# A change to a kernel

A Trainium2 kernel in raw Bass. Each change is traced through the code before it is run; then its result is given, and at the end why.

## The inputs

From the reference program:

~~~python
D_MODEL = 2048
BATCH = 1
SEQ = 256
DEPTH = 1
GRID_W = 64
CTX_LEN = 256
EPS = 1e-6
N_BRANCH = 3
N_MOD = 6
N_HEADS = 16
N_KV_HEADS = 4
HEAD_DIM = 128
GROUP = N_HEADS // N_KV_HEADS
ROPE_PAIRS = HEAD_DIM // 4
ROPE_THETA = 10000.0
Q_BLOCK = 128
Q_WIDTH = N_HEADS * HEAD_DIM
KV_WIDTH = N_KV_HEADS * HEAD_DIM
LRU_WIDTH = D_MODEL
LRU_BLOCKS = 16
LRU_BLOCK = LRU_WIDTH // LRU_BLOCKS
LRU_CONV = 4
LRU_C = 8.0
SC_WIDTH = D_MODEL
SC_CONV = 3
PEER_HEADS = 8
PEER_NKEYS = 128
PEER_EXPERTS = PEER_NKEYS * PEER_NKEYS
PEER_QDIM = 256
PEER_TOPK = 16
PEER_BLOCK = 64
IN_SPLITS = (Q_WIDTH, KV_WIDTH, KV_WIDTH, LRU_WIDTH, LRU_WIDTH, SC_WIDTH, SC_WIDTH, SC_WIDTH, N_BRANCH * D_MODEL)
IN_WIDTH = Q_WIDTH + 2 * KV_WIDTH + 2 * LRU_WIDTH + 3 * SC_WIDTH + N_BRANCH * D_MODEL
kernel_name = 'hybrid_dit_gqa_rglru_shortconv_peer'
~~~

The reference program's inputs, by name, type and shape:

~~~text
x: float32 [1, 256, 2048]
c: float32 [1, 2048]
ctx: float32 [1, 256, 2048]
c_ctx: float32 [2048]
w_mod: float32 [1, 2048, 12288]
b_mod: float32 [1, 12288]
norm_mix: float32 [1, 2048]
norm_ffn: float32 [1, 2048]
w_in: float32 [1, 2048, 19456]
q_norm: float32 [1, 128]
k_norm: float32 [1, 128]
lru_conv_w: float32 [1, 4, 2048]
lru_conv_b: float32 [1, 2048]
lru_wa: float32 [1, 2, 16, 128, 128]
lru_ba: float32 [1, 2, 2048]
lru_wx: float32 [1, 2, 16, 128, 128]
lru_bx: float32 [1, 2, 2048]
lru_lambda: float32 [1, 2, 2048]
sc_conv_w: float32 [1, 3, 2048]
sc_conv_b: float32 [1, 2048]
w_o_attn: float32 [1, 2048, 2048]
w_o_lru: float32 [1, 2048, 2048]
w_o_sc: float32 [1, 2048, 2048]
w_out: float32 [1, 2048, 2048]
peer_wq: float32 [1, 2048, 2048]
peer_k1: float32 [1, 8, 128, 128]
peer_k2: float32 [1, 8, 128, 128]
peer_u: float32 [1, 16384, 2048]
peer_v: float32 [1, 16384, 2048]
~~~

## The kernel

This version passes the check below. Parts that the changes do not touch are left out, as marked.

~~~python
import numpy as np
import concourse.bass as bass
from concourse import mybir
from contextlib import ExitStack
F32 = mybir.dt.float32
F32R = mybir.dt.float32r
U32 = mybir.dt.uint32
ALU = mybir.AluOpType
ACT = mybir.ActivationFunctionType
AX = mybir.AxisListType
P = 128
D = 2048
KT = D // P
T = 256
CW = 256
HK = KT // 2
NCH = D // CW
HEADS, KVH, HD = 16, 4, 128
GRID_W = 64
ROPE_PAIRS = HD // 4
EPS = 1e-6
LRU_TAPS, SC_TAPS = 4, 3
PH, NKEYS, TOPK = 8, 128, 16
EXPERTS = NKEYS * NKEYS
RING = 4
PIECE = HK // 2
SPLITS = 4
AHEAD = 5
TINY = 1e-30
LOW = -3.0e38
GELU_A, GELU_S = 0.044715, 2.0 * (2.0 / np.pi) ** 0.5
SCALE = float(HD) ** -0.5
MOD_H = 2 * 2 * NCH
LRU0 = MOD_H
OUT0 = LRU0 + 4 * NCH
KV0 = OUT0 + 4 * NCH
Q0 = KV0 + 8
OUT1 = Q0 + 2 * NCH
SC0 = OUT1 + 4 * NCH
OUT2 = SC0 + 6 * NCH
WO0 = OUT2 + 4 * NCH
WQ0 = WO0 + 2 * NCH
HALVES = WQ0 + 2 * PH
MT = 4 * D // P
PCOLS, _at = {}, 0
for _name, _n in (("c", 2 * KT), ("b_mod", 2 * KT), ("norm_mix", KT), ("q_norm", 1), ("k_norm", 1),
                  ("lru_w", LRU_TAPS * KT), ("lru_b", KT), ("ba", 2 * KT), ("bx", 2 * KT), ("lam", 2 * KT),
                  ("sc_w", SC_TAPS * KT), ("sc_b", KT)):
    PCOLS[_name] = (_at, _n)
    _at += _n
PW = _at
CC = {"ident": (0, P), "rot": (P, P), "cos": (2 * P, T), "sin": (2 * P + T, T), "iota": (2 * P + 2 * T, TOPK)}
CCW = 2 * P + 2 * T + TOPK
class Steps:
    def __init__(self, sem, names, primed=False):
        self.sem, self.names, self.ahead, self.next = sem, list(names), len(names) if primed else 0, 0
        assert len(set(self.names)) == len(self.names)
    def inc(self, name):
        assert self.names[self.next % len(self.names)] == name, (name, self.names[self.next % len(self.names)])
        self.next += 1
        return self.sem, 1
    def at(self, i, name):
        return self.sem, i * len(self.names) + (self.ahead + self.names.index(name) + 1)
ARENA = 212800
def build(nc, a_stream, a_params, a_consts, a_x, a_ctx, a_gates, a_crow, a_wmod, a_bmod, a_gffn, a_keys, a_u, a_v, out):
    ctx = ExitStack()
    with ctx:
        m_dram = nc.dram_tensor("m_rows", [4, D], F32, kind="Internal").ap()
        m_flat = m_dram.rearrange("r (c n) -> (r c) n", n=P)
        x2_dram = nc.dram_tensor("x2_rows", [2, P, D], F32, kind="Internal").ap()
        def sem(name):
            return ctx.enter_context(nc.semaphore(name))
        OFF = -(-nc.sbuf_base // 32) * 32
        ctx.enter_context(nc.sbuf_tensor("arena", [P, ARENA // 4 + 8], F32))
        def sb(name, offset, shape, dt=F32):
            size = int(np.prod(shape[1:])) * 4
            assert offset % 32 == 0 and offset + size <= ARENA, (name, offset, size)
            return nc.alloc_sbuf_tensor_at(name, shape, dt, offset=OFF + offset)
        HB = HK * CW * 4
        W = [sb(f"w{s}", s * HB, [P, HK, CW]) for s in range(RING)]
        R_SPLIT = RING * HB
# ... lines 82 to 92 stand in the diff
        y = sb("y", R_Y, [P, KT, T])
        R_E = 180224
        R_C = 204800
        par = sb("par", R_C, [P, PW])
        con = sb("con", R_C + 1312, [P, CCW])
        R_D = R_C + 1312 + CCW * 4
        ones = sb("ones", R_D, [P, P])
        sT = sb("sT", R_D + 512, [P, KT, 2])
        mcol = sb("mcol", R_D + 640, [P, 2 * KT, 2])
        cof = sb("cof", R_D + 896, [P, 2, 2 * KT])
        tiny = sb("tiny", R_D + 1152, [P, 2])
        def pc(name, i=0, n=1):
            return par[:, PCOLS[name][0] + i:PCOLS[name][0] + i + n]
        ident = con[:, 0:P]
        rotm = con[:, P:2 * P]
        cosT = con[:, 2 * P:2 * P + T]
        sinT = con[:, 2 * P + T:2 * P + 2 * T]
        iota = con[:, 2 * P + 2 * T:CCW]
        xs = sb("xs", R_BR, [P, 4, D])
        xT = sb("xT", R_Y, [P, KT, 4 * P])
        junk = sb("junk", R_SPLIT, [P, D])
        ssq = sb("ssq", R_SPLIT + 8192, [P, 4])
        rin0 = sb("rin0", R_SPLIT + 8224, [P, 4])
        sig0 = sb("sig0", R_SPLIT + 8256, [P, 2 * KT])
        mrow = sb("mrow", R_SPLIT + 16384, [P, 2 * D])
        lm = [sb(f"lm{i}", R_SPLIT + 8448 + 128 * i, [P, 2 * KT]) for i in range(6)]
        o = R_Y
        wg = sb("wg", o, [P, 2, 4, P]); o += 4096
        pad = sb("pad", o, [P, 2, 2, T + LRU_TAPS - 1]); o += 4160
        ub = sb("ub", o, [P, 2, 2 * T]); o += 4096
        tt_ = sb("tt", o, [P, 2, 2 * T]); o += 4096
        aa = sb("aa", o, [P, 2, 2 * T]); o += 4096
        sq = sb("sq", o, [P, 2, 2 * T]); o += 4096
        iu = sb("iu", o, [P, 2, 2 * T]); o += 4096
        hf = sb("hf", o, [P, 2 * T]); o += 2048
        hb = sb("hb", o, [P, 2 * T]); o += 2048
        gp = sb("gp", o, [P, 2 * T]); o += 2048
        gl = sb("gl", o, [P, 2 * T]); o += 2048
        hs = sb("hs", o, [P, T]); o += 1024
        sg0 = sb("sg0", R_C - 2048, [P, 2 * T])
        assert o <= R_C - 2048
        sg = sb("sg", R_E, [P, 2 * T])
        zt = sb("zt", R_E + 2048, [P, 2 * T])
        mr = [sb(f"mr{i}", R_E + 4096 + i * 8192, [P, D]) for i in range(2)]
        srow = sb("srow", R_HC + 16384, [P, D])
        ssig = sb("ssig", R_HC + 24576, [P, D])
        brow = sb("brow", R_D + 1216, [P, P])
        mrows = sb("mrows", R_D + 1728, [P, P])
        mcols = sb("mcols", R_D + 2240, [P, MT])
        kT = sb("kT", R_E, [P, KVH, 2 * T])
        vT = sb("vT", R_E + 8192, [P, 4, KVH * HD])
        o = R_HC
        kS = sb("kS", o, [P, 2 * T]); o += 2048
        vS = sb("vS", o, [P, 4, HD]); o += 2048
        nsq = sb("nsq", o, [P, 2 * T]); o += 2048
        nri = sb("nri", o, [P, 2 * T]); o += 2048
        qn = sb("qn", o, [P, 2 * T]); o += 2048
        rt1 = sb("rt1", o, [P, 2 * T]); o += 2048
        rt2 = sb("rt2", o, [P, 2 * T]); o += 2048
        qr = sb("qr", o, [P, 2, 2 * T]); o += 4096
# ... lines 153 to 159 stand in the diff
        cb = sb("cb", R_HC + 6176, [P, 2 * T])
# ... lines 161 to 179 stand in the diff
        rep = sb("rep", o, [P, 2 * NKEYS]); o += 1024
        cand = sb("cand", o, [P, TOPK, TOPK]); o += 1024
        crep = sb("crep", o, [P, TOPK, TOPK]); o += 1024
        oh = sb("oh", o, [P, TOPK, TOPK]); o += 1024
        dg = sb("dg", o, [P, 4, P]); o += 2048
        tv = sb("tv", o, [P, 2, TOPK]); o += 128
        ti = sb("ti", o, [P, 2, TOPK], U32); o += 128
        tif = sb("tif", o, [P, 2, TOPK]); o += 128
        ts_ = sb("ts_", o, [P, TOPK]); o += 64
        tp = sb("tp", o, [P, TOPK], U32); o += 64
        tph = sb("tph", o, [P, 2, TOPK], U32); o += 128
        tpf = sb("tpf", o, [P, 2, TOPK]); o += 128
        te = sb("te", o, [P, 2, TOPK]); o += 128
        tn = sb("tn", o, [P, 8]); o += 32
        idx = sb("idx", o, [P, 2, 2, TOPK], U32); o += 256
        gate = sb("gate", o, [P, 2, TOPK]); o += 128
        dot = sb("dot", o, [P, 2, TOPK]); o += 128
        gw = sb("gw", o, [P, TOPK]); o += 64
        gs = sb("gs", o, [P, TOPK]); o += 64
        wt = sb("wt", o, [P, 2, TOPK]); o += 128
        assert o <= R_C, o
        fst = sb("fst", R_D + 1184, [P, 8])
        junk2 = sb("junk2", R_BR + 16384, [P, D])
        ps = ctx.enter_context(nc.psum_tensor("ps", [P, 8, 2 * T], F32))
        arrived = [sem(f"arrived{s}") for s in range(RING)]
        piece_used = sem("piece_used")
        hi_done, lo_done = sem("hi_done"), sem("lo_done")
        apart_count = [sem("apart_dve"), sem("apart_pool")]
        par_in, xs_in = sem("par_in"), sem("xs_in")
        wg_in, x2_in, m_in = sem("wg_in"), sem("x2_in"), sem("m_in")
        mr_in = [sem("mr_in0"), sem("mr_in1")]
        crow_in, brow_in, m_stored = sem("crow_in"), sem("brow_in"), sem("m_stored")
        rows_in = sem("rows_in")
        keys_in, x2_stored, last_in, stored = sem("keys_in"), sem("x2_stored"), sem("last_in"), sem("stored")
        u_in = [sem(f"u_in{i}") for i in range(NU)]
        v_in = [sem(f"v_in{i}") for i in range(NV)]
        A0 = Steps(sem("act_start"), ["sig", "ez"] + [f"ss{i}" for i in range(4)] + ["rt"])
        V0_ = Steps(sem("dve_start"), ["ones", "tiny", "eps", "st", "neg", "abs", "z2", "rz", "s", "s2", "q0"]
                    + [f"q{i}" for i in range(1, 8)] + ["s1", "mx", "sp", "c4", "c8", "rin"] + [f"xn{i}" for i in range(4)]
                    + [f"xT{k}" for k in range(KT)])
        PM = Steps(sem("pe_mod"), ["rows"])
        AH = Steps(sem("act_h"), [f"{w}{k}" for k in range(KT) for w in ("c", "x")])
        P0 = Steps(sem("pe_start"), [f"xT{k}" for k in range(KT)])
        VM = Steps(sem("dve_mod"), ["m0", "m1"], primed=True)
        LAG = 2
        VH = Steps(sem("dve_h"), ["col", "b", "sc"] + [w for k in range(KT + LAG) for w in
                   [f"{w}{k}" for w in "cx" if k < KT] + [f"lo_{w}{k - LAG}" for w in "cx" if k >= LAG]])
        PL = Steps(sem("pe_lru"), [f"g{b}{d}{w}" for b in (0, 1) for d in (0, 1) for w in "ri"], primed=True)
        AD = Steps(sem("act_pad"), ["pad0", "pad1"], primed=True)
        AL = Steps(sem("act_lru"), ["gq"] + [w for b in (0, 1) for w in
                   [f"{w}{b}" for w in ("r0_", "i0_", "r1_", "i1_", "t0_", "t1_", "e0_", "e1_", "sq")] + ([] if b else ["gs"])], primed=True)
        VT = Steps(sem("dve_taps"), [f"tap{b}{k}" for b in (0, 1) for k in range(4)], primed=True)
        VL = Steps(sem("dve_lru"), [w for b in (0, 1) for w in [f"{w}{b}" for w in ("iu", "rc", "n1", "n2")] + ([] if b else ["gp", "gx"])
                   + [f"{w}{b}" for w in ("a", "dq", "dr", "sf", "sc", "sx", "hs")] + ([] if b else ["gl"])
                   + [f"{w}{b}" for w in ("ly", "bh", "bl")]], primed=True)
        VZ = Steps(sem("dve_pad"), ["lru", "sc"])
        AO = [Steps(sem(f"act_out{b}"), ["sg"], primed=True) for b in range(3)]
        VO = [Steps(sem(f"dve_out{b}"), ["z"] + ["ya"] * (b > 0) + ["yh", "yl"] * (b == 2), primed=True) for b in range(3)]
        VC = Steps(sem("dve_products"), ["p0", "p1"], primed=True)
        AC = Steps(sem("act_silu"), ["sig"])
        VY = Steps(sem("dve_silu"), ["s"])
        PT = Steps(sem("pe_mrows"), ["t"])
        VB = Steps(sem("dve_mrows"), ["b"])
        VK = Steps(sem("dve_kv"), ["v0", "v1", "v2", "v3"] + [f"{w}{h}" for h in range(KVH)
                   for w in ("rc", "kn", "kc", "t1", "t2", "kr")])
        AK = Steps(sem("act_kv"), [f"{w}{h}" for h in range(KVH) for w in ("sq", "rt")])
        PK = Steps(sem("pe_kv"), [f"{w}{h}" for h in range(KVH) for w in ("ss", "rot")])
        SB = (4, 5, 2)
        units = [(c, hh, qt) for c in (0, 1) for hh in (0, 1) for qt in (0, 1)]
        def of_half(name, units_, c):
            return [f"{name}{c}{hh}{qt}" for hh, qt in (divmod(n, 2) for n in units_)]
        PN = Steps(sem("pe_qnorm"), ["ss", "rot"], primed=True)
        AN = Steps(sem("act_qnorm"), ["sq", "rt"], primed=True)
        VN = Steps(sem("dve_qnorm"), ["rc", "qn", "t1", "t2", "qr"], primed=True)
        PQ = Steps(sem("pe_q"), [w for c in (0, 1) for w in
                   of_half("s", (0, 1, 2), c) + of_half("t", (0,), c) + of_half("s", (3,), c) + of_half("t", (1,), c) + [f"o{c}0"]
                   + of_half("t", (2, 3), c) + [f"o{c}1"]], primed=True)
        AQ = Steps(sem("act_q"), [w for c in (0, 1) for w in
                   of_half("ex", (0, 1, 2), c) + of_half("pt", (0,), c) + of_half("ex", (3,), c) + of_half("pt", (1, 2, 3), c)], primed=True)
        two_steps = lambda a, b, n, c: of_half(a, (n,), c) + of_half(b, (n,), c)
        VQ = Steps(sem("dve_q"), [w for c in (0, 1) for w in
                   two_steps("mx", "nm", 0, c) + two_steps("mx", "nm", 1, c) + two_steps("rs", "pn", 0, c)
                   + two_steps("mx", "nm", 2, c) + two_steps("rs", "pn", 1, c) + two_steps("mx", "nm", 3, c)
                   + two_steps("rs", "pn", 2, c) + [f"av{c}0", f"al{c}0"] + two_steps("rs", "pn", 3, c) + [f"av{c}1", f"al{c}1"]],
                   primed=True)
        staged = sem("staged")
        AS = Steps(sem("act_sc"), ["cg0", "cg1"], primed=True)
        VS = Steps(sem("dve_sc"), [w for i in (0, 1) for w in [f"cu{i}"] + [f"k{k}{b}_{i}" for k in range(SC_TAPS) for b in (0, 1)] + [f"{w}{i}" for w in ("bg", "bh", "bl")]], primed=True)
        VW = Steps(sem("dve_wout"), [f"{w}{c}{t}" for c in (0, 1) for t in (0, 1) for w in ("m", "a")], primed=True)
        VF = Steps(sem("dve_ffn"), ["g1", "rc0"] + [f"{w}{t}{half}" for half in (0, 1) for t in (0, 1) for w in ("hm", "ha")] + ["acc0"])
        AF = Steps(sem("act_ffn"), ["ss0", "ss1", "rt"] + [f"hT{k}" for k in range(KT)])
        PF = Steps(sem("pe_ffn"), [f"hT{k}" for k in range(KT)])
        PR = Steps(sem("pe_route"), ["s0", "s1"])
        AR = Steps(sem("act_queries"), ["q"])
        AX_ = Steps(sem("act_gates"), ["ex0", "ex1"])
        top = [f"{w}{s}" for s in (0, 1) for w in ("ma", "ia", "mr", "mb", "ib")]
        VR = Steps(sem("dve_route"), [w + f"_{t}" for t in (0, 1) for w in top + ["cand", "ma2", "ia2", "mr2", "mb2", "ib2",
                   "fi", "nm", "hi", "lo", "fp", "o1", "p1", "e1", "o2", "p2", "e2", "idx", "rg", "gt"]])
        AG = Steps(sem("act_gelu"), ["sg0", "sg1"])
        AE = Steps(sem("act_experts"), [f"dg{t}{k}" for t in (0, 1) for k in range(TOPK)], primed=True)
        VE = Steps(sem("dve_experts"), [w for t in (0, 1) for w in [f"d{t}{k}" for k in range(TOPK)]
                   + [f"{w}{t}" for w in ("g1", "g2", "g3", "g4", "w")]], primed=True)
        VA = Steps(sem("dve_adds"), ["ac0", "ac1"], primed=True)
        PE_ = Steps(sem("pe_experts"), [f"v{t}{k}" for t in (0, 1) for k in range(TOPK)], primed=True)
        VX = Steps(sem("dve_last"), ["m0", "o0", "m1", "o1"])
        PRIMED_V = [VM, VT, VL, VC] + VO + [VN, VQ, VS, VW, VE, VA]
        PRIMED_A = [AD, AL] + AO + [AN, AQ, AS, AE]
        PRIMED_P = [PL, PN, PQ, PE_]
        block = ctx.enter_context(nc.Block())
        def apart(engine):
            engine.sem_inc(apart_count[engine is nc.gpsimd], 1)
        @block.sync
        def _(sp):
            for s in range(RING):
                sp.dma_start(W[s][:, :, :], a_stream[s].rearrange("p (k n) -> p k n", n=CW)).then_inc(arrived[s], 16)
            def load(i, s):
                sp.dma_start(W[s][:, :, :], a_stream[bass.ds(i * RING + s, 1), :, :].rearrange("o p (k n) -> (o p) k n", n=CW))\
                    .then_inc(arrived[s], 16)
            def by_pe(i0, i1):
                with sp.Fori(i0, i1) as i:
                    for s in range(RING):
                        sp.wait_ge(piece_used, i * (2 * RING) + 2 * (s - RING + 1))
                        load(i, s)
            by_pe(1, LRU0 // RING + 1)
            with sp.Fori(LRU0 // RING + 1, WQ0 // RING + 1) as i:
                for s in range(RING):
                    sp.wait_ge(lo_done, i * (2 * RING) + 2 * (s - RING + 1 - LRU0))
                    load(i, s)
            by_pe(WQ0 // RING + 1, HALVES // RING)
            for t in (0, 1):
                sp.wait_ge(*VX.at(0, f"o{t}"))
                sp.dma_start(out[t], acc[:, t, :]).then_inc(stored, 16)
            sp.wait_ge(stored, 32)
        @block.tensor
        def _(pe):
            for st_ in PRIMED_P:
                pe.sem_inc(st_.sem, st_.ahead)
            mm = nc.tensor.matmul
            def pieces(first, turn, per, p0, n):
                for p in range(p0, p0 + n):
                    pe.wait_ge(lo_done, turn * per + 2 * (first - LRU0) + p + 1)
                    yield (p - p0) * PIECE, wh[p % SPLITS], wl[p % SPLITS]
            def proj(first, turn, p0, outs, moving, per=8, part=range(4)):
                for p in part:
                    (k0, hi, lo), = pieces(first, turn, per, p0 + p, 1)
                    for kk in range(PIECE):
                        k = p * PIECE + kk
                        started = set()
                        for blk in (0, 1):
                            cols = slice(blk * P, (blk + 1) * P)
                            for w, parts in ((hi, (0, 1)), (lo, (0,))):
                                for i, src in enumerate(moving):
                                    bank, c0 = outs(blk, i)
                                    for part_ in parts:
                                        last = mm(ps[:, bank, c0:c0 + T], w[:, kk, cols], src[part_][:, k, :],
# ... lines 335 to 340 stand in the diff
                    for kk in range(PIECE):
                        k = p * PIECE + kk
                        for t, (src, tile) in enumerate(still):
                            out_, first_in_bank = outs(t)
                            cols = slice(tile * P, (tile + 1) * P)
                            mm(out_, src[0][:, k, cols], hi[:, kk, :], start=(k == 0 and first_in_bank), stop=False, skip_group_check=True)
                            mm(out_, src[0][:, k, cols], lo[:, kk, :], start=False, stop=False, skip_group_check=True)
                            last = mm(out_, src[1][:, k, cols], hi[:, kk, :], start=False, stop=(k == KT - 1), skip_group_check=True)
                    last.then_inc(piece_used, 1)
            def mod_turns(i0, i1):
                with pe.Fori(i0, i1) as i:
                    for c in (0, 1):
                        pe.wait_ge(*VM.at(i - 1, f"m{c}"))
                        for q in (0, 1):
                            s = 2 * c + q
                            pe.wait_ge(arrived[s], i * 16 + 16)
                            for kk in range(HK):
                                k = q * HK + kk
                                last = mm(ps[0:2, c, 0:CW], sT[:, k, :], W[s][:, kk, :], start=(k == 0), stop=(k == KT - 1))
                            last.then_inc(piece_used, 2)
            pe.wait_ge(*V0_.at(0, "st"))
            mod_turns(0, MOD_H // 8)
            pe.wait_ge(par_in, 32)
            for k in range(KT):
                if k == 0:
                    pe.wait_ge(*V0_.at(0, "xn3"))
                if k >= 4:
                    pe.wait_ge(*V0_.at(0, f"xT{k - 4}"))
                for t in range(4):
                    last = nc.tensor.transpose(ps[:, 4 + k % 4, t * P:(t + 1) * P], xs[:, t, k * P:(k + 1) * P], ident)
                last.then_inc(*P0.inc(f"xT{k}"))
            mod_turns(MOD_H // 8, MOD_H // 4)
            pe.wait_ge(*VM.at(MOD_H // 4 - 1, "m1"))
            for i in range(2 * KT):
                last = nc.tensor.transpose(ps[:, 2, 2 * i:2 * i + 2], mrow[0:2, i * P:(i + 1) * P], ident[0:2, 0:2])
# ... lines 376 to 382 stand in the diff
                    pe.wait_ge(*(AL.at(j, "e1_0") if b else AL.at(j - 1, "e1_1")))
                    pe.wait_ge(*(VL.at(j, "iu0") if b else VL.at(j - 1, "iu1")))
                    for d in (0, 1):
                        for w in (0, 1):
                            mm(ps[:, 3 + 2 * w + d, :], wg[:, b, 2 * d + w, :], ub[:, b, :], start=True, stop=True)\
                                .then_inc(*PL.inc(f"g{b}{d}{'ri'[w]}"))
                pe.wait_ge(*VL.at(j - 1, "gl"))
                proj(LRU0, j, 4, lambda blk, i: (2, blk * T), (hx,))
                pe.wait_ge(wg_in, j * 16 + 16)
# ... lines 392 to 398 stand in the diff
            lru_turn(NCH - 1, False)
            def out_section(n, h0):
                with pe.Fori(0, NCH) as j:
                    pe.wait_ge(*AO[n].at(j - 1, "sg"))
                    proj(h0, j, 0, lambda blk, i: (0, blk * T), (hx,))
                    if n == 0:
                        pe.wait_ge(*VL.at(NCH - 1, "bl1"))
                        pe.wait_ge(*VO[n].at(j - 1, "z"))
                    elif n == 1:
                        pe.wait_ge(*VQ.at(KVH - 1, "al11"))
                        pe.wait_ge(*VO[n].at(j - 1, "z"))
                    else:
                        pe.wait_ge(*VS.at(NCH // 2 - 1, "bl1"))
                        pe.wait_ge(*VO[n].at(j - 1, "z"))
                    proj(h0, j, 4, lambda blk, i: (1, blk * T), (br,))
# ... lines 414 to 420 stand in the diff
            def q_piece(turn, p):
                proj(Q0, turn, p // 4 * 4, lambda blk, i: (p // 4 % 2, blk * T), (hx,), part=(p % 4,))
            def k_ss(h):
                pe.wait_ge(*AK.at(0, f"sq{h}"))
                pe.wait_ge(*VK.at(0, "v3"))
                mm(ps[:, 4 + 2 * (h % 2), :], ones[:, :], nsq[:, :], start=True, stop=True).then_inc(*PK.inc(f"ss{h}"))
            def k_rot(h):
                pe.wait_ge(*VK.at(0, f"kn{h}"))
                mm(ps[:, 5 + 2 * (h % 2), 0:T], rotm, qn[:, T:2 * T], start=True, stop=True).then_inc(*PK.inc(f"rot{h}"))
            def q_ss(u):
                pe.wait_ge(*AN.at(u, "sq"))
                pe.wait_ge(*VN.at(u - 1, "t2"))
                mm(ps[:, 3, :], ones[:, :], nsq[:, :], start=True, stop=True).then_inc(*PN.inc("ss"))
            def q_rot(u):
                pe.wait_ge(*VN.at(u, "qn"))
                mm(ps[:, 3, :], rotm, qn[:, :], start=True, stop=True).then_inc(*PN.inc("rot"))
            k_ss(0)
            k_rot(0)
            q_piece(0, 0)
            k_ss(1)
            q_piece(0, 1)
            q_piece(0, 2)
            k_rot(1)
            k_ss(2)
            q_piece(0, 3)
            q_piece(0, 4)
            k_rot(2)
            k_ss(3)
            q_piece(0, 5)
            q_piece(0, 6)
            k_rot(3)
            q_ss(0)
            q_piece(0, 7)
            q_rot(0)
            def attention_turn(g, more):
                for c in (0, 1):
                    project, norm = more, more or c == 0
                    def score(m):
                        n = 4 * c + m
                        _, hh, qt = units[n]
                        if n >= 3:
                            pe.wait_ge(*AQ.at(g, "ex%d%d%d" % units[n - 3]))
                        mm(ps[:, SB[n % 3], :], qr[:, c, hh * T + qt * P:hh * T + (qt + 1) * P], kS[:, :], start=True, stop=True)\
                            .then_inc(*PQ.inc(f"s{c}{hh}{qt}"))
                    def turned(m):
                        n = 4 * c + m
                        _, hh, qt = units[n]
                        pe.wait_ge(*VQ.at(g, f"pn{c}{hh}{qt}"))
                        pe.wait_ge(*(AQ.at(g, "pt%d%d%d" % units[n - 1]) if n else AQ.at(g - 1, "pt111")))
                        for kt in range(4):
                            last = nc.tensor.transpose(ps[:, 6, kt * P:(kt + 1) * P], pr[:, n % 3, kt * P:(kt + 1) * P], ident)
                        last.then_inc(*PQ.inc(f"t{c}{hh}{qt}"))
                    def weighted(hh):
                        pe.wait_ge(*AQ.at(g, f"pt{c}{hh}1"))
                        pe.wait_ge(staged, 2 * g + 2)
                        pe.wait_ge(*(VQ.at(g, "al%d%d" % divmod(2 * c + hh - 1, 2)) if c or hh else VQ.at(g - 1, "al11")))
                        for kt in range(4):
                            last = mm(ps[:, 7, 0:T], vS[:, kt, :], pT[:, hh, kt, :], start=(kt == 0), stop=(kt == 3))
                        last.then_inc(*PQ.inc(f"o{c}{hh}"))
                    pe.wait_ge(*VN.at(g * 2 + c, "qr"))
                    pe.wait_ge(staged, 2 * g + 1)
                    score(0)
                    score(1)
                    if project:
                        q_piece(g, 8 + 4 * c)
                    if norm:
                        q_ss(g * 2 + (c + 1))
                    score(2)
                    turned(0)
                    if project:
                        q_piece(g, 9 + 4 * c)
                    score(3)
                    turned(1)
                    weighted(0)
                    if project:
                        q_piece(g, 10 + 4 * c)
                    if norm:
# ... lines 498 to 510 left out
            with pe.Fori(0, NCH // 2) as i:
                for w in (0, 1):
                    pe.wait_ge(*VS.at(i - 1, f"bg{w}"))
                    for c in range(3):
                        proj(SC0, i, 12 * w + 4 * c, lambda blk, _: (3 * w + c, blk * T), (hx,), per=24)
# ... lines 516 to 524 left out
            for k in range(KT):
# ... lines 526 to 529 left out
                for t in (0, 1):
                    last = nc.tensor.transpose(ps[:, 4 + k % 4, t * P:(t + 1) * P], hN[:, t, k * P:(k + 1) * P], ident)
                last.then_inc(*PF.inc(f"hT{k}"))
            pe.wait_ge(*AF.at(0, f"hT{KT - 1}"))
            def route(turn, slot0):
                for q in (0, 1):
                    s = slot0 + q
                    pe.wait_ge(arrived[s], turn * 16 + 16 * (WQ0 // RING + 1))
                    for kk in range(HK):
                        k = q * HK + kk
                        for blk in (0, 1):
                            last = mm(ps[:, 4, blk * T:(blk + 1) * T], W[s][:, kk, blk * P:(blk + 1) * P], hT[:, k, :],
                                      start=(k == 0 and blk == 0), stop=(k == KT - 1), skip_group_check=True)
                    last.then_inc(piece_used, 2)
            def scores(h, first=False):
                pe.wait_ge(*AR.at(h, "q"))
                if not first:
                    pe.wait_ge(*VR.at(h - 1, "ib1_1"))
                pe.wait_ge(keys_in, h * 16 + 16)
                for t in (0, 1):
                    for s in (0, 1):
                        last = mm(ps[:, 5 + t, s * NKEYS:(s + 1) * NKEYS], qT[:, s, t * P:(t + 1) * P], keys[:, s, :],
                                  start=(s == 0), stop=True, skip_group_check=True)
                    last.then_inc(*PR.inc(f"s{t}"))
            def experts(h, *tiles):
                for t in tiles:
                    for k in range(TOPK):
# ... lines 557 to 561 left out
                        for b in range(4):
                            last = mm(ps[:, b, :], dg[:, k % 4, :], V[n % NV][:, b * 512:(b + 1) * 512],
                                      start=(k == 0), stop=(k == TOPK - 1))
                        last.then_inc(*PE_.inc(f"v{t}{k}"))
# ... lines 566 to 578 left out
        def _(act):
# ... lines 580 to 597 left out
            fn(rin0[:, :], ssq[:, :], ACT.Sqrt, scale=1.0 / D, bias=tiny[:, 1:2]).then_inc(*A0.inc("rt"))
            def split(first, turn, per, p, slots=None):
                s, q = (p // 2) % RING, p % 2
                act.wait_ge(arrived[s], turn * (per * 2) + 16 * ((first + p // 2) // RING + 1))
                act.wait_ge(piece_used, turn * per + (2 * first + p - SPLITS + 1))
                fn(wh[p % SPLITS][:, :, :], W[s][:, q * PIECE:(q + 1) * PIECE, :], ACT.Copy).then_inc(hi_done, 1)
            for k in range(KT):
                for w, to, at in (("c", hc, 0), ("x", hx, T)):
                    act.wait_ge(*VH.at(0, f"{w}{k}"))
                    if k % PIECE == 0 and w == "c":
                        split(LRU0, 0, 0, k // PIECE)
# ... lines 609 to 611 left out
            split(LRU0, 0, 0, AHEAD - 1)
            split(LRU0, 0, 0, 5)
            split(LRU0, 0, 0, 6)
            def pads(j, used):
                act.wait_ge(piece_used, used)
# ... lines 617 to 620 left out
            pads(0, 2 * LRU0 + 4)
            split(LRU0, 0, 0, 7)
            def lru_turn(j, more):
                def gate_work(b):
                    for d in (0, 1):
                        for w, name in enumerate(("ba", "bx")):
# ... lines 627 to 639 left out
                for p in (8, 9, 10):
                    split(LRU0, j, 8, p)
                act.wait_ge(piece_used, j * 8 + (2 * LRU0 + 8))
                act.wait_ge(*VL.at(j - 1, "gl"))
                fn(gp[:, :], ps[:, 2, :], ACT.Square).then_inc(*AL.inc("gq"))
                split(LRU0, j, 8, 11)
# ... lines 646 to 648 left out
                if more:
                    for p in (12, 13, 14):
                        split(LRU0, j, 8, p)
                    pads(j + 1, j * 8 + (2 * LRU0 + 12))
                    split(LRU0, j, 8, 15)
# ... lines 654 to 658 left out
                else:
                    split(LRU0, j, 8, 12)
# ... lines 661 to 663 left out
            def out_section(n, h0):
                with act.Fori(0, NCH) as j:
                    for p in (5, 6, 7):
                        split(h0, j, 8, p)
                    act.wait_ge(piece_used, j * 8 + (2 * h0 + 4))
# ... lines 669 to 673 left out
            for p in range(5, 20):
                split(KV0, 0, 0, p)
            act.wait_ge(piece_used, 2 * Q0)
# ... lines 677 to 685 left out
            def q_square(u, c, used):
                act.wait_ge(piece_used, used)
# ... lines 688 to 767 left out
            act.dma_start(srow[:, :], a_crow.to_broadcast([P, D])).then_inc(crow_in, 16)
# ... lines 769 to 773 left out
            with act.Fori(0, NCH // 2) as i:
                for w in (0, 1):
                    for p in (5, 6, 7):
                        split(SC0, i, 24, 12 * w + p)
                    act.wait_ge(piece_used, i * 24 + (2 * SC0 + 12 * w + 4))
# ... lines 779 to 785 left out
            act.wait_ge(piece_used, 2 * WO0)
# ... lines 787 to 789 left out
            for i, r in enumerate((m2r, m3r, m4r)):
                act.dma_start(r[:, :], m_dram[i:i + 1, :].to_broadcast([P, D])).then_inc(rows_in, 16)
            act.dma_start(gfr[:, :], a_gffn.to_broadcast([P, D])).then_inc(rows_in, 16)
# ... lines 793 to 805 left out
            fn(fst[:, 2:4], fst[:, 0:2], ACT.Sqrt, scale=1.0 / D, bias=tiny[:, 1:2]).then_inc(*AF.inc("rt"))
# ... lines 807 to 811 left out
            act.dma_start(m5r[:, :], m_dram[3:4, :].to_broadcast([P, D])).then_inc(last_in, 16)
            def queries(h, first=False):
                act.wait_ge(piece_used, h * 4 + (2 * WQ0 + 4))
                if not first:
# ... lines 816 to 832 left out
            def turn(h, more=True, queries_too=True):
# ... lines 834 to 837 left out
                if not more:
                    act.wait_ge(*VE.at(h, "g31"))
                    act.wait_ge(x2_stored, 32)
                    act.dma_start(x2b[:, :, :], x2_dram.rearrange("t p d -> p t d")).then_inc(last_in, 16)
# ... lines 842 to 849 left out
            with act.Fori(0, PH - 2) as h:
                turn(h)
            turn(PH - 2, queries_too=False)
            turn(PH - 1, more=False, queries_too=False)
        @block.vector
        def _(dve):
# ... lines 856 to 863 left out
            def low(first, turn, per, p):
                s, q = (p // 2) % RING, p % 2
                dve.wait_ge(hi_done, turn * per + (2 * (first - LRU0) + p + 1))
                tt(wl[p % SPLITS][:, :, :], W[s][:, q * PIECE:(q + 1) * PIECE, :], wh[p % SPLITS][:, :, :].bitcast(F32), ALU.subtract)\
                    .then_inc(lo_done, 1)
            def mod_rows(i0, i1):
                with dve.Fori(i0, i1) as i:
                    for c in (0, 1):
                        dve.wait_ge(piece_used, i * 8 + (4 * c + 4))
# ... lines 873 to 917 left out
            for k in range(KT + LAG):
# ... lines 919 to 922 left out
                if k >= LAG:
                    i = k - LAG
                    for w, to, at in (("c", hc, 0), ("x", hx, T)):
                        dve.wait_ge(*AH.at(0, f"{w}{i}"))
                        tt(to[1][:, i, :], xT[:, i, at:at + T], to[0][:, i, :].bitcast(F32), ALU.subtract).then_inc(*VH.inc(f"lo_{w}{i}"))
                if k < KT and k % PIECE == PIECE - 1:
                    low(LRU0, 0, 0, k // PIECE)
# ... lines 930 to 987 left out
            def lru_turn(j, more):
                low(LRU0, j, 8, 11)
# ... lines 990 to 993 left out
                if more:
                    low(LRU0, j, 8, 12)
                scans(j, 0)
                if more:
                    low(LRU0, j, 8, 13)
                lru_out(j, 0)
                if more:
                    low(LRU0, j, 8, 14)
                    taps(j + 1, 0)
                    low(LRU0, j, 8, 15)
# ... lines 1004 to 1007 left out
                if more:
                    low(LRU0, j, 8, 16)
                drives(j, 1)
                if more:
                    low(LRU0, j, 8, 17)
                scans(j, 1)
                low(LRU0, j, 8, 18 if more else 12)
                lru_out(j, 1)
            low(LRU0, 0, 0, 4)
            low(LRU0, 0, 0, 5)
            low(LRU0, 0, 0, 6)
            taps(0, 0)
            low(LRU0, 0, 0, 7)
            taps(0, 1)
            low(LRU0, 0, 0, 8)
            low(LRU0, 0, 0, 9)
            low(LRU0, 0, 0, 10)
# ... lines 1025 to 1031 left out
            def out_section(n, h0):
                with dve.Fori(0, NCH) as j:
# ... lines 1034 to 1039 left out
                    dve.wait_ge(piece_used, j * 8 + (2 * h0 + 8))
# ... lines 1041 to 1058 left out
            for p in range(5, 20):
                low(KV0, 0, 0, p)
            dve.wait_ge(piece_used, 2 * Q0)
# ... lines 1062 to 1155 left out
            with dve.Fori(0, NCH // 2) as i:
                for w in (0, 1):
# ... lines 1158 to 1162 left out
                    dve.wait_ge(piece_used, i * 24 + (2 * SC0 + 12 * w + 8))
# ... lines 1164 to 1167 left out
                    for k in range(SC_TAPS):
                        if k:
                            dve.wait_ge(*VS.at(i, f"k{k - 1}1_{w}"))
                        for b in (0, 1):
                            wk = par[:, bass.ds(i * 4 + (PCOLS["sc_w"][0] + k * KT + 2 * w + b), 1)]
                            if k == 0:
                                tsc(cv[:, b, :], cu[:, b, 0:T], wk, par[:, bass.ds(i * 4 + (PCOLS["sc_b"][0] + 2 * w + b), 1)],
                                    ALU.mult, ALU.add).then_inc(*VS.inc(f"k0{b}_{w}"))
# ... lines 1176 to 1179 left out
                    dve.wait_ge(piece_used, i * 24 + (2 * SC0 + 12 * w + 12))
# ... lines 1181 to 1196 left out
            def out_rows(i, more):
                for c in (0, 1):
                    for p in (range(5, 8), range(8, 12))[c] if more or c == 0 else ():
                        low(WO0, i, 8, p)
                    dve.wait_ge(piece_used, i * 8 + (2 * WO0 + 4 * c + 4))
# ... lines 1202 to 1216 left out
            for half in (0, 1):
                cols_ = slice(half * D // 2, (half + 1) * D // 2)
                for t in (0, 1):
                    stt(hN[:, t, cols_], x2[:, t, cols_], fst[:, 4 + t:5 + t], gfr[:, cols_], ALU.mult, ALU.mult).then_inc(*VF.inc(f"hm{t}{half}"))
                    dve.wait_ge(*VF.at(0, f"hm{t}{half}"))
                    tt(hN[:, t, cols_], hN[:, t, cols_], m3r[:, cols_], ALU.add).then_inc(*VF.inc(f"ha{t}{half}"))
            nc.vector.memset(acc[:, :, :], 0.0).then_inc(*VF.inc("acc0"))
            dve.wait_ge(*VF.at(0, "acc0"))
            def route(h, t, odd, used=True):
# ... lines 1226 to 1241 left out
                for s in (0, 1):
                    part = slice(s * NKEYS, (s + 1) * NKEYS)
                    first8(ps[:, 5 + t, part], rep[:, part], tv[:, s, :], ti[:, s, :], f"ma{s}", f"ia{s}", f"mr{s}")
                    yield
                    next8(rep[:, part], tv[:, s, :], ti[:, s, :], f"mr{s}", f"mb{s}", f"ib{s}")
# ... lines 1247 to 1261 left out
                tsc(tph[:, 0, :], tp[:, :], 4, None, ALU.logical_shift_right).then_inc(*VR.inc(n("hi")))
                tsc(tph[:, 1, :], tp[:, :], TOPK - 1, None, ALU.bitwise_and).then_inc(*VR.inc(n("lo")))
                dve.wait_ge(*VR.at(h, n("lo")))
# ... lines 1265 to 1284 left out
            def dots(h, t, routed=(), added=None):
                routed = iter(routed)
                for k in range(TOPK):
                    n = t * TOPK + k
                    dve.wait_ge(u_in[n % NU], h * (2 * TOPK // NU * 16) + 16 * (n // NU + 1))
                    stt(U[n % NU][:, :], U[n % NU][:, :], 1.0, hN[:, t, :], ALU.mult, ALU.mult, accum_out=dot[:, t, k:k + 1])\
# ... lines 1291 to 1306 left out
            def add(h, t):
                dve.wait_ge(*PE_.at(h, f"v{t}{TOPK - 1}"))
                tt(acc[:, t, :], acc[:, t, :], ps[:, 0:4, :].rearrange("p b n -> p (b n)"), ALU.add).then_inc(*VA.inc(f"ac{t}"))
            def turn(h, odd, used=True):
                dots(h, 1, route(h + 1, 0, 1 - odd, used), (h - 1, 1))
                dots(h + 1, 0, route(h + 1, 1, 1 - odd, used), (h, 0))
            def final(t):
                dve.wait_ge(*VA.at(PH - 1, f"ac{t}"))
                dve.wait_ge(last_in, 32)
                tt(acc[:, t, :], acc[:, t, :], m5r[:, :], ALU.mult).then_inc(*VX.inc(f"m{t}"))
                dve.wait_ge(*VX.at(0, f"m{t}"))
                tt(acc[:, t, :], acc[:, t, :], x2b[:, t, :], ALU.add).then_inc(*VX.inc(f"o{t}"))
# ... lines 1319 to 1325 left out
            with dve.Fori(0, PH // 2 - 1) as i:
                turn(i * 2 + 1, 1)
                turn(i * 2 + 2, 0)
# ... lines 1329 to 1334 left out
        def _(pool):
# ... lines 1336 to 1340 left out
            def rows_u(h, odd, t, k):
# ... lines 1342 to 1344 left out
                pool.wait_ge(*(VE.at(h, "d%d%d" % divmod(n - NU, TOPK)) if n >= NU else VE.at(h - 1, f"d1{TOPK - NU + k}")))
                apart(pool)
                nc.gpsimd.indirect_dma_start(out=U[n % NU][:, :], out_offset=None, in_=a_u,
                                             in_offset=bass.IndirectOffsetOnAxis(ap=idx[:, odd, t, k:k + 1], axis=0)).then_inc(u_in[n % NU], 16)
# ... lines 1349 to 1354 left out
            def turn(h, odd, more=True, begun=0):
# ... lines 1356 to 1364 left out
            for k in range(TOPK):
                rows_u(0, 0, 0, k)
                if k == NU - 1:
# ... lines 1368 to 1370 left out
            turn(0, 0, begun=4)
            with pool.Fori(0, PH // 2 - 1) as i:
                turn(i * 2 + 1, 1)
                turn(i * 2 + 2, 0)
            turn(PH - 1, 1, more=False)
def kernel(**inputs):
# ... lines 1377 to 1379 left out
    def cols(v):
# ... lines 1381 to 1386 left out
    q, k, v, lx, lg, bg, cg, u, g0, g1, g2 = (int(x) // CW * 2 for x in np.cumsum(
        [0, D, KVH * HD, KVH * HD] + [D] * 7))
# ... lines 1389 to 1396 left out
    assert len(stream) == HALVES
    cc = np.stack([cols(a["c"])[:, :], cols(a["c_ctx"])], axis=2).reshape(P, 2 * KT)
    params = np.concatenate([
        cc, cols(a["b_mod"][0, :2 * D]), cols(a["norm_mix"]), a["q_norm"].reshape(P, 1), a["k_norm"].reshape(P, 1),
        cols(a["lru_conv_w"][0]), cols(a["lru_conv_b"]), cols(a["lru_ba"][0]), cols(a["lru_bx"][0]), cols(a["lru_lambda"][0]),
        cols(a["sc_conv_w"][0]), cols(a["sc_conv_b"])], axis=1)
# ... lines 1403 to 1416 left out
    arrays = {
        "stream": stream, "params": params, "consts": consts, "x": a["x"][0], "ctx": a["ctx"][0], "gates": gates,
        "crow": a["c"],
        "wmod": a["w_mod"][0, :, 2 * D:].T.reshape(MT, P, D), "bmod": a["b_mod"][0, 2 * D:].reshape(MT, P), "gffn": a["norm_ffn"], "keys": keys,
# ... lines 1421 to 1427 left out
    args.append(nc.dram_tensor("out", (2, P, D), F32, kind="ExternalOutput").ap())
    build(nc, *args)
    r = run(nc, [{f"in_{k}": v for k, v in arrays.items()}], core_ids=[0])
    return r.results[0]["out"].reshape(1, 2 * P, D)
~~~

## The check

Each version is built for the chip and then run in the instruction-level simulator with its race detector on. The run must end, and the outputs must be finite and agree with the reference within bounds. A version can fail by a data race, a semaphore race, a deadlock, NaN or inf, wrong values, a read of memory that it has not written, or a refusal by the build. The simulator fills memory that was never written with NaN and refuses most reads of bytes that still belong to an earlier tile.

## Change 1, to the kernel above

~~~diff
--- before.py
+++ after.py
@@ -82,11 +82,11 @@
         PB = PIECE * CW * 4
         wh = [sb(f"wh{i}", R_SPLIT + i * PB, [P, PIECE, CW], F32R) for i in range(SPLITS)]
         wl = [sb(f"wl{i}", R_SPLIT + (SPLITS + i) * PB, [P, PIECE, CW], F32R) for i in range(SPLITS)]
-        R_HX = 65536
+        R_HX = 98304
         pair = lambda name, at: [sb(name + w, at + i * KT * T * 4, [P, KT, T], F32R) for i, w in enumerate(("_hi", "_lo"))]
-        hx = pair("hx", R_HX)
-        R_HC = 98304
-        hc = pair("hc", R_HC)
+        R_HC = 65536
+        both = sb("both", R_HC, [P, 2, 2, KT, T], F32R)
+        hc, hx = [[both[:, w, i, :, :] for i in (0, 1)] for w in (0, 1)]
         R_BR = 131072
         br = pair("br", R_BR)
         R_Y = 163840
@@ -153,7 +153,7 @@
         pr = sb("pr", o, [P, 3, 2 * T]); o += 6144
         pT = sb("pT", o, [P, 2, 4, T]); o += 8192
         st = sb("st", R_D + 3264, [P, 8, 4])
-        assert o <= R_BR
+        assert o <= R_HC + 32768
         cg = sb("cg", R_HC, [P, 2 * T])
         cu = sb("cu", R_HC + 2048, [P, 2, T + SC_TAPS - 1])
         cv = sb("cv", R_HC + 4128, [P, 2, T])
@@ -161,19 +161,19 @@
         yf = pair("y", R_HC)
         x2 = sb("x2", R_HX, [P, 2, D])
         xm = sb("xm", R_E, [P, CW])
-        hN = sb("hN", R_HX + 16384, [P, 2, D])
+        hN = sb("hN", R_HC + 16384, [P, 2, D])
         hT = sb("hT", R_HC, [P, KT, T])
         NU, NV = 4, 8
-        U = [sb(f"u{i}", R_HC + 16384 + 8192 * i, [P, D]) for i in range(NU)]
+        U = [sb(f"u{i}", R_HX + 16384 + 8192 * i, [P, D]) for i in range(NU)]
         V = [sb(f"v{i}", at, [P, D]) for i, at in enumerate(
             [R_SPLIT + 8192 * i for i in range(4)] + [R_HX, R_HX + 8192, R_Y + 8192, R_Y + 16384])]
-        acc = sb("acc", R_HC + 16384 + 8192 * NU, [P, 2, D])
+        acc = sb("acc", R_HX + 16384 + 8192 * NU, [P, 2, D])
         m2r = sb("m2r", R_Y, [P, D])
         m3r = sb("m3r", R_Y + 8192, [P, D])
         m4r = sb("m4r", R_BR, [P, D])
         gfr = sb("gfr", R_BR + 8192, [P, D])
         m5r = sb("m5r", R_Y, [P, D])
-        x2b = sb("x2b", R_HC + 16384, [P, 2, D])
+        x2b = sb("x2b", R_HX + 16384, [P, 2, D])
         o = R_Y + 24576
         keys = sb("keys", o, [P, 2, NKEYS]); o += 1024
         qT = sb("qT", o, [P, 2, T]); o += 2048
@@ -335,6 +335,17 @@
                                                   start=(k == 0 and bank not in started), stop=(k == KT - 1), skip_group_check=True)
                                         started.add(bank)
                     last.then_inc(piece_used, 1)
+            def proj_both(first, turn, p0, banks, per=8, part=range(4)):
+                for p in part:
+                    (k0, hi, lo), = pieces(first, turn, per, p0 + p, 1)
+                    for kk in range(PIECE):
+                        k = p * PIECE + kk
+                        for blk in (0, 1):
+                            cols = slice(blk * P, (blk + 1) * P)
+                            for n, (w, part_) in enumerate(((hi, 0), (hi, 1), (lo, 0))):
+                                last = mm(ps[:, banks + blk, :].rearrange("p (s t) -> p s t", s=2), w[:, kk, cols], both[:, :, part_, k, :],
+                                          start=(k == 0 and n == 0), stop=(k == KT - 1 and n == 2), skip_group_check=True)
+                    last.then_inc(piece_used, 1)
             def tokens(first, turn, per, p0, outs, still):
                 for p in range(4):
                     (k0, hi, lo), = pieces(first, turn, per, p0 + p, 1)
@@ -376,7 +387,7 @@
             last.then_inc(*PM.inc("rows"))
             for p in range(4):
                 pe.wait_ge(*VH.at(0, f"lo_x{(p + 1) * PIECE - 1}"))
-                proj(LRU0, 0, 0, lambda blk, i: (blk, i * T), (hc, hx), part=(p,))
+                proj_both(LRU0, 0, 0, 0, part=(p,))
             def lru_turn(j, more):
                 def gate_products(b):
                     pe.wait_ge(*VT.at(j, f"tap{b}3"))
@@ -392,7 +403,7 @@
                 gate_products(0)
                 if more:
                     pe.wait_ge(*AD.at(j, "pad1"))
-                    proj(LRU0, j, 8, lambda blk, i: (blk, i * T), (hc, hx))
+                    proj_both(LRU0, j, 8, 0)
                 gate_products(1)
             with pe.Fori(0, NCH - 1) as j:
                 lru_turn(j, True)
@@ -414,7 +425,7 @@
             out_section(0, OUT0)
             pe.wait_ge(*VO[0].at(NCH - 1, "z"))
             for c in (0, 1):
-                proj(KV0, 0, 4 * c, lambda blk, i: (2 * c + blk, i * T), (hc, hx))
+                proj_both(KV0, 0, 4 * c, 2 * c)
             for c in (0, 1):
                 tokens(KV0, 0, 0, 8 + 4 * c, lambda t: (ps[:, 4 + 2 * c + t // 2, (t % 2) * CW:(t % 2 + 1) * CW], t % 2 == 0),
                        [(hc, 0), (hc, 1), (hx, 0), (hx, 1)])
~~~

### Trace

**Step 1. Inventory of the diff.**
- Hunk 82: `R_HX` goes 65536 → 98304 and `R_HC` 98304 → 65536. One tensor `both` [P,2,2,KT,T] F32R at `R_HC` replaces the two pairs; `hc` and `hx` become slices of it.
- Hunk 153: the assert bound becomes `R_HC + 32768`.
- Hunk 161: `hN` moves to `R_HC + 16384`; `U`, `acc` and `x2b` are based on `R_HX`. `x2`, `hT`, `yf` and `V[4:6]` keep their formulas but move with the bases.
- Hunk 335: new `proj_both`, on banks `banks+blk`, semaphores `lo_done` and `piece_used`.
- Hunks 376, 392, 414: three `proj` calls over `(hc, hx)` become `proj_both` at banks 0/1, 0/1 and 2c/2c+1.

**Step 2. Size and place of `both`.** Each of the four parts is 16·256·4 = 16384 bytes, 65536 in total. It spans 65536..131072 and ends at `R_BR`. The split region ends at 32768 + 8·4096 = 65536. Part [w,i] starts at 65536 + 32768w + 16384i, so hc_hi is 65536, hc_lo 81920, hx_hi 98304, hx_lo 114688. `R_HX = 98304` therefore names the true start of hx. Neither neighbour is overlapped.

**Step 3. Slices as operands.** Do the old uses still index correctly? `both[:, w, i, :, :]` has shape [P, KT, T]. `src[part_][:, k, :]`, `src[0][:, k, cols]` and `to[1][:, i, :]` take three indices, and `to[0][:, i, :].bitcast(F32)` already worked on an access pattern. Slicing an access pattern again is what `a_stream[...]` does. The shapes agree; left-out uses in the ACT code cannot be checked.

**Step 4. Attention scratch.** From `o = R_HC`: seven buffers of 2048 (kS, vS, nsq, nri, qn, rt1, rt2) give 14336; qr 4096 → 18432; pr 6144 → 24576; pT 8192 → 32768. The final o is 98304, and the assert asks o <= 98304. It holds with zero bytes spare, and the scratch does not enter hx_hi, which the Q projections still read.

**Step 5. Other `R_HC` scratch.** `srow` is 81920..90112 and `ssig` 90112..98304, both within the new hc slot. cg, cu, cv and cb start at the base: cb ends at 6176+2048 = 8224. `yf` is 65536..98304, filled in branch 2 while hx is read at 98304 and up. These occupants have the same relation to hc as before, and none touches hx.

**Step 6. FFN buffers by address.**
- x2: 98304..114688, over hx_hi as before.
- hT: 65536..81920, over yf_hi as before.
- hN: 81920..98304, the same absolute address as before, but its earlier occupant is now yf_lo instead of hx_lo.
- U: 114688..147456, the same absolute addresses; U[0] and U[1] now lie over hx_lo instead of yf_lo.
- acc: 147456..163840, and x2b 114688..131072, both unchanged.
- V[4], V[5]: 98304..114688, over x2 as before.

No two of hT, hN, x2, U and acc overlap. Only the hN/yf_lo and U/hx_lo pairs are new histories.

**Step 7. Can hN overwrite yf_lo while the output product reads it?** The first printed writer is `stt(hN[:, t, cols_], x2..., fst[:, 4 + t:5 + t], ...)`. Its scale is the reciprocal of the root, and `fn(fst[:, 2:4], fst[:, 0:2], ACT.Sqrt...)` covers both tiles together. Both sums of squares need complete x2 rows, which come from the last output products. The DVE also runs `dve.wait_ge(piece_used, i * 8 + (2 * WO0 + 4 * c + 4))` before consuming each half; for i=3 (D/CW=8 chunks, two per turn), c=1 that is 2·WO0+32, all the pieces. The same engine issues the `hm` writes later. The final `piece_used` count rides on the matmul itself, and the Trainium skill, in its TensorE page, states that matmuls start and end in program order. The yf_lo reads have thus ended before hN is written. Whether the left-out squares use hN as scratch is not printed; they would still follow completed x2 rows.

**Step 8. Can U overwrite hx_lo too early?** U gathers use `idx`, produced by routing, which follows hT, which follows hN. The last hx reader is branch 2's gate projection, which precedes the output product on PE. That order is covered by the same `piece_used` chain.

**Step 9. Operands of the new matmul.** The moving operand `both[:, :, part_, k, :]` is [P,2,256] with outer step 2·16·256 = 8192 elements. Does this step cross partitions? The row of `both` is 16384 elements, and the farthest start is 8192+4096+15·256 = 16128, ending at 16384: inside the row. The step is below the 32768 that fails in a 16-bit field. 512 moving columns is the limit the TensorE page gives for all dtypes. The output `ps[:, banks + blk, :]` viewed as [P,2,256] is 2048 contiguous bytes, exactly one bank. Both matmul inputs are F32R, as before. All operands meet those limits.

**Step 10. PSUM accumulation.** At k=0, blk 0: the (hi,0) product starts bank 0 over all 512 columns; (hi,1) and (lo,0) accumulate. blk 1 does the same in bank 1. Parts p=1..3 have k=4..15, so no restart happens. Middle trip k=7: three accumulating products per bank. Last, k=15: stop on n=2. The terms are hi·hi, hi·lo and lo·hi per source, the old set. Columns 0..255 hold hc (w=0) and 256..511 hold hx, matching `(blk, i * T)`. In KV0, `2*c` gives banks 0/1 then 2/3, matching `(2 * c + blk, i * T)`.

**Step 11. Initial data.** Part p waits for `lo_x{4p+3}`. DVE issues lo_c then lo_x for each k, each after `AH.at(0, f"{w}{i}")`, so the low parts and ACT's high parts for k up to 4p+3 exist. The waited value counts increments of in-order DVE instructions. Part 0 reads k 0..3, part 3 reads k 12..15; every element read has been written.

**Step 12. Counts.** `pieces(first, turn, per, p0 + p, 1)` yields once with the same arguments as in `proj`, and there is one `piece_used` increment per part. The LRU call at p0=8 waits lo_done for j·8+9..j·8+12 with LRU0 as base; at j=6 it is 57..60. KV0 uses turn 0, so default `per=8` contributes zero, even though its `tokens` call passes 0. The last matmul of a part is in the blk 1 bank, and all earlier ones end before it, so the count also covers blk 0. `pe.wait_ge(*AD.at(j, "pad1"))` remains before the LRU call and protects banks 0 and 1. No count changes.

**Step 13. Weighing.** No fault emerged. The riskiest new access is hN over yf_lo, closed by the `piece_used` wait in `out_rows` ahead of `hm`. The second is the two-part moving pattern, closed by its step of 8192 and its end at element 16384 of the row. What stays open is left-out code and how the builder handles that pattern. The forecast is that the version passes.

Verdict before the run: it passes the check (chance of passing: 88 in 100).

### Result

The version passed the check. It also gave the right result on a Trainium2 chip.

## Why change 1 passed

A near version read memory that it had not written, or went out of bounds:

~~~text
RuntimeError: Attempt to read data for sbuf tensor both_65 (id: 23) accessed memory that's potentially conflicting with
  - hx_hi_61 (line 78, 
~~~

From that version to this one:

~~~diff
--- before.py
+++ after.py
@@ -85,8 +85,7 @@
         R_HX = 98304
         pair = lambda name, at: [sb(name + w, at + i * KT * T * 4, [P, KT, T], F32R) for i, w in enumerate(("_hi", "_lo"))]
-        hx = pair("hx", R_HX)
         R_HC = 65536
-        hc = pair("hc", R_HC)
         both = sb("both", R_HC, [P, 2, 2, KT, T], F32R)
+        hc, hx = [[both[:, w, i, :, :] for i in (0, 1)] for w in (0, 1)]
         R_BR = 131072
         br = pair("br", R_BR)
~~~

The place most easily broken is ownership of the bytes 65536..131072, not their addresses. `both = sb("both", R_HC, [P, 2, 2, KT, T], F32R)` lays its four parts at 65536, 81920, 98304 and 114688, where hc_hi, hc_lo, hx_hi and hx_lo belong. `proj_both` reads them through `both[:, :, part_, k, :]`, while other code still fills them as `hx` and `hc`.

The near version kept `hx = pair("hx", R_HX)` and `hc = pair("hc", R_HC)` beside `both`. That made separate tensors over the same bytes. Data was written under names such as hx_hi and then read under both, and the checker refused: reading `both_65` was "potentially conflicting with" `hx_hi_61`. The line `hc, hx = [[both[:, w, i, :, :] for i in (0, 1)] for w in (0, 1)]` makes the old names slices of the one tensor, so the vector engine's `tt(to[1][:, i, :], ...)` writes `both` itself.

The deciding rule is the checker's, from the stated check and the message: bytes are read under the tensor that wrote them. The addresses agree in both versions, so the refusal points to names rather than wrong data. The near version's result on a chip is not run.

The trace in hindsight. The forecast was right. Steps 2, 3 and 11 came nearest: addresses, slice shapes, and the order of filling before reading. None says that `hc` and `hx` must be slices of `both` for the read to be accepted, which is what the near version's message turns on; step 11's "every element read has been written" stops before the owner's name. The pass settles the open doubt about how the builder takes the two-part moving pattern, and the chip's right result supports it there too. Step 3 left the ACT uses unseen, and step 7 left the unprinted squares open; no fault appeared from either.

To carry over. When a change adds a wider tensor over bytes that existing tensors occupy, check that every writer fills it through slices of that same tensor, because equal addresses do not satisfy this checker.
